# A change to a kernel

A Trainium2 kernel in raw Bass. Each change is traced through the code before it is run; then its result is given, and at the end why.

## The inputs

From the reference program:

~~~python
D_MODEL = 1024
BATCH = 1
SEQ = 1024
DEPTH = 2
CHUNK = 64
Q_BLOCK = 128
HEAD_DIM = 64
EPS = 1e-5
NEG = -1e30
A_HEADS = 4
A_V_DIM = 2 * HEAD_DIM
B_HEADS = 4
B_KV_HEADS = 2
B_GROUP = B_HEADS // B_KV_HEADS
B_WINDOW = 128
B_WIN_CHUNKS = B_WINDOW // CHUNK
C_HEADS = 4
N_ALIBI = A_HEADS + B_HEADS
D_MIX = A_HEADS * A_V_DIM + B_HEADS * HEAD_DIM + C_HEADS * HEAD_DIM
D_FF = 4 * D_MODEL
SPLIT_SIZES = (
    A_HEADS * 2 * HEAD_DIM,
    A_HEADS * 2 * HEAD_DIM,
    A_HEADS * A_V_DIM,
    B_HEADS * HEAD_DIM,
    B_KV_HEADS * HEAD_DIM,
    B_KV_HEADS * HEAD_DIM,
    C_HEADS * HEAD_DIM,
    C_HEADS * HEAD_DIM,
    C_HEADS * HEAD_DIM,
    C_HEADS,
)
D_IN = sum(SPLIT_SIZES)
kernel_name = "hybrid_diff_swa_sink_fox_block"
_drawn_inputs = setup_inputs
def setup_inputs(seed: int = 0) -> dict:
    key = jax.random.key(seed)
    ks = jax.random.split(key, 13)
    nrm = jax.random.normal
    f32 = jnp.float32
    x = nrm(ks[0], (BATCH, SEQ, D_MODEL), f32)
    w_in = nrm(ks[1], (DEPTH, D_MODEL, D_IN), f32) * D_MODEL ** -0.5
    a_lambda = 0.1 * nrm(ks[2], (DEPTH, 4, HEAD_DIM), f32)
    a_subln = 1.0 + 0.02 * nrm(ks[3], (DEPTH, A_V_DIM), f32)
    b_sinks = 0.5 * nrm(ks[4], (DEPTH, B_HEADS), f32)
    c_fbias = 3.0 + 0.5 * nrm(ks[5], (DEPTH, C_HEADS), f32)
    w_out = nrm(ks[6], (DEPTH, D_MIX, D_MODEL), f32) * D_MIX ** -0.5
    g_mix = 1.0 + 0.02 * nrm(ks[7], (DEPTH, D_MODEL), f32)
    g_mlp = 1.0 + 0.02 * nrm(ks[8], (DEPTH, D_MODEL), f32)
    w_up = nrm(ks[9], (DEPTH, D_MODEL, D_FF), f32) * D_MODEL ** -0.5
    w_down = nrm(ks[10], (DEPTH, D_FF, D_MODEL), f32) * D_FF ** -0.5
    g_final = 1.0 + 0.02 * nrm(ks[11], (D_MODEL,), f32)
    return {"x": x, "w_in": w_in, "a_lambda": a_lambda, "a_subln": a_subln, "b_sinks": b_sinks,
            "c_fbias": c_fbias, "w_out": w_out, "g_mix": g_mix, "g_mlp": g_mlp,
            "w_up": w_up, "w_down": w_down, "g_final": g_final}
def setup_inputs(seed=0):
    import zlib
    import numpy as np
    out = dict(_drawn_inputs(seed))
    spreads = {}
    factors = {'a_subln': 4.618, 'b_sinks': 37.517, 'g_final': 23.147, 'c_fbias': 22.976, 'g_mlp': 4.792}
    for name, (base, spread) in spreads.items():
        noise = np.random.default_rng([zlib.crc32(name.encode()), seed]).standard_normal(out[name].shape)
        drawn = base * np.exp(spread * noise) if base else spread * noise
        out[name] = __import__('jax').numpy.asarray(drawn.astype(out[name].dtype))
    for name, factor in factors.items():
        out[name] = (out[name] * factor).astype(out[name].dtype)
    return out
~~~

## The kernel

This version passes the check below. Parts that the changes do not touch are left out, as marked.

~~~python
import math
from contextlib import ExitStack
import numpy as np
import concourse.bass as bass
from concourse import mybir
F32 = mybir.dt.float32
F32R = mybir.dt.float32r
ALU = mybir.AluOpType
ACT = mybir.ActivationFunctionType
AX = mybir.AxisListType
P = 128
BANK = 512
KB = 1024
class Half:
    def __init__(self, index, step, units, slab=None, side=0):
        self.index, self.step, self.units, self.slab, self.side = index, step, units, slab, side
        self.blocks = sum(n for _, _, n in units)
        self.last = False
        self.used = None
        self.frees = 0
class Slot:
    def __init__(self, step, first, half):
        self.step, self.first, self.half = step, first, half
        self.values = None
        self.pieces, self.ends, self.ended, self.split = [], None, None, []
        self.turns_v = None
        self.summed = None
        self.unfold = None
        self.stored = None
        self.exps = []
        self.second = False
def hybrid_encoder(nc, x, w_in, a_lambda, a_subln, b_sinks, c_fbias, w_out, g_mix, g_mlp,
                   w_up, w_down, g_final, out):
    _, S, D = x.shape
    DEPTH = w_in.shape[0]
    HD = a_lambda.shape[2]
    AH, BH, CH = 4, b_sinks.shape[1], c_fbias.shape[1]
    F = w_up.shape[2]
    CHUNK = 64
    EPS = 1e-5
    NEG = -1e30
    NC = D // P
    NQ = S // P
    GROUPS = F // D
    assert (S, D, HD, F) == (1024, 1024, 64, 4096) and NC == 8 and NQ == 8 and DEPTH == 2
    OFF_AK = AH * 2 * HD
    OFF_AV = 2 * OFF_AK
    OFF_BQ = OFF_AV + AH * 2 * HD
    OFF_BK = OFF_BQ + BH * HD
    OFF_BV = OFF_BK + BH * HD // 2
    OFF_CQ = OFF_BV + BH * HD // 2
    OFF_CK = OFF_CQ + CH * HD
    OFF_CV = OFF_CK + CH * HD
    OFF_CF = OFF_CV + CH * HD
    D_IN = OFF_CF + CH
    assert D_IN == w_in.shape[2]
    F_ROW = P - CH
    ORDER = [("B", 0), ("B", 1), ("C", 0), ("C", 1), ("A", 0), ("A", 1), ("A", 2), ("A", 3)]
    PAIRS = len(ORDER)
    FIRST_A = 4
    SLOPE_A = [2.0 ** (-8.0 * (2 * h + 1) / (AH + BH)) for h in range(AH)]
    SLOPE_B = [2.0 ** (-8.0 * (2 * h + 2) / (AH + BH)) for h in range(BH)]
    SLOPES = [(SLOPE_B[n], SLOPE_B[2 + n]) if g == "B" else (1.0, 1.0) if g == "C" else (SLOPE_A[n],) * 2
              for g, n in ORDER]
    Q, K, V_ = 0, 1, 2
    SLABS = [None, (0, Q), (0, K), (0, V_), (1, Q), (2, K), (2, Q), (2, V_)]
    for p in range(3, PAIRS):
        SLABS += [(p, Q), (p, K), (p, V_)]
    IN = len(SLABS)
    OUT = IN
    EXTRA = IN + 4
    LATE = 6
    NPARTIAL = 4
    OFIN = [4, 5, 0, 1, 6, 2, 7, 3]
    FINAL_OUT_PS = [0, 1, 3, 0, 1, 3, 0, 1]
    NPLAIN = 2
    NP = (F // P - NPLAIN) // 2
    NFFN = NPLAIN + GROUPS * NC
    LOADS = IN + 9 + NFFN
    DONE = IN + 8 + NFFN
    EVACS = IN + NPARTIAL + 8 + NFFN
    FFN_LOAD, FFN_DONE, FFN_EVAC = IN + 9, IN + 8, IN + NPARTIAL + 8
    NSPLIT = IN - 1
    NTURNS = sum(1 for s in SLABS if s and s[1] == V_)
    def slab_of(p, kind):
        return SLABS.index((0 if ORDER[p][0] == "B" and kind != Q else p, kind))
    def q_slot(p):
        return p % 2
    def kv_slot(p):
        return 0 if ORDER[p][0] == "B" else (p + 1) % 2
    def chunk_of(slab):
        return (slab + NC // 2) % NC
    NT = PAIRS * NQ
    def window(t):
        p, i = t // NQ, t % NQ
        blocks = min(i + 1, 2) if ORDER[p][0] == "B" else i + 1
        return i + 1 - blocks, blocks
    def phases(t):
        return 1 if window(t)[1] <= 4 else 2
    PHASE0 = [sum(phases(u) for u in range(t)) for t in range(NT + 1)]
    NPHASE = PHASE0[NT]
    PIECES = {0: [2] * 8, 1: [3, 3, 2, 3, 3, 2, 0, 4], 2: [2, 2, 3, 3, 2, 4, 4, 4], 3: [4, 3, 3, 2, 2, 3, 3, 4],
              4: [4, 3, 3, 2, 3, 3, 2, 4], 5: [4, 3, 3, 2, 3, 3, 2, 4], 6: [4, 3, 3, 2, 3, 3, 2, 3],
              7: [3, 3, 3, 2, 2, 2, 3, 3]}
    MIX_AT = {53: [0, 1], 54: [2, 3], 55: [4, 5], 61: [6]}
    SCALE_AT = {FIRST_A * NQ + 2 * NQ + 3: (0, 2), FIRST_A * NQ + 3 * NQ + 2: (2, 3)}
    halves, slots = [], []
    def add_half(step, units, slab=None, side=0):
        halves.append(Half(len(halves), step, units, slab, side))
        return halves[-1]
# ... lines 111 to 134 left out
    MIX_LAST = [add_half(None, [(0, 4 * side, 4)], NC - 1, side) for side in range(2)]
    NHALF = len(halves)
# ... lines 137 to 147 left out
    NUSED = used
# ... lines 149 to 169 left out
    def folds(t):
        return ORDER[t // NQ][0] == "C"
    def load_of(done):
        return done if done < EXTRA else done + 1
# ... lines 174 to 208 left out
    def load_done(n):
        return n if n < EXTRA else n - 1
    FINAL_PS = (0, 1, 3)
    H = S // 2
    PROD = 7
    P1, P5, P6, P2, P7, P3, P4 = range(PROD)
    T1, T2, T3, T4 = range(4)
    C11, C22, C12, C21 = range(4)
    DOWN_PS = 0 if NP % 2 else 2
    U_ORDER = [4, 5, 6, 7, 0, 1, 2, 3]
    x_rows = x[0].rearrange("(b p) d -> p b d", p=P)
    out_rows = out[0].rearrange("(b p) d -> p b d", p=P)
    x_saved = nc.dram_tensor("x_saved", (P, NC, S), F32, kind="Internal").ap()
    cum_saved = nc.dram_tensor("cum_saved", (DEPTH, CH * S), F32, kind="Internal").ap()
    u_saved = nc.dram_tensor("u_saved", (F // P, P, S), F32, kind="Internal").ap()
    with ExitStack() as ctx:
        def sem(name):
            return ctx.enter_context(nc.semaphore(name))
        base = (nc.sbuf_base + 31) // 32 * 32
        def place(name, shape, offset, dtype=F32):
            return nc.alloc_sbuf_tensor_at(name, shape, dtype, offset=base + offset)
        W_AT, REGION_AT, PT_AT = 0, (20 * KB, 84 * KB), 148 * KB
        RMS_AT, TMP_AT, GATE_AT, X_AT, T_AT = 156 * KB, 160 * KB, 164 * KB, 168 * KB, 200 * KB
# ... lines 232 to 279 left out
        def small(name, shape, dtype=F32):
            t = place(name, shape, cursor[0], dtype)
            cursor[0] += (4 * int(np.prod(shape[1:])) + 31) // 32 * 32
            assert base + cursor[0] <= nc.sbuf_usable_end
            return t
# ... lines 285 to 291 left out
        NPAR = (2 * DEPTH + 1) * NC
# ... lines 293 to 317 left out
        ps = [ctx.enter_context(nc.psum_tensor(f"ps{i}", [P, 2 * BANK], F32)) for i in range(4)]
# ... lines 319 to 321 left out
        slab_done = sem("slab_done")
# ... lines 323 to 371 left out
        setup_pe = sem("setup_pe")
        par_loaded = sem("par_loaded")
        bc_loaded = sem("bc_loaded")
        out_done = sem("out_done")
        t_scaled = sem("t_scaled")
        t_made = sem("t_made")
        t_hi_done = sem("t_hi_done")
        t_split = sem("t_split")
        a_loaded = [sem(f"a_loaded{i}") for i in range(2)]
        a_summed = sem("a_summed")
        a_hi_done = sem("a_hi_done")
        a_split = sem("a_split")
        product = sem("product")
        c_copied = sem("c_copied")
        c_read = sem("c_read")
        c_added = sem("c_added")
        u_squared = sem("u_squared")
        ring_stored = [sem(f"ring_stored{i}") for i in range(2)]
        c_stored = [sem(f"c_stored{b}") for b in range(4)]
        u_loaded = [sem(f"u_loaded{i}") for i in range(4)]
        u_hi_done = sem("u_hi_done")
        block = ctx.enter_context(nc.Block())
        def w_dram(matrix, l):
            return matrix[l].rearrange("(c p) n -> p c n", p=P)
        def w_slot(l, done):
            return (DONE * l + done) % 2
        def bank_of(l, half):
            return (NHALF * l + half.index) % 2
        def pair_bank(n, which):
            if n % 2 == 0:
                return ps[2][:, 0:BANK] if which == "Z" else ps[3][:, 0:BANK] if which == "X" else ps[3][:, BANK:2 * BANK]
            return ps[1][:, 0:BANK] if which == "Z" else ps[0][:, 0:BANK] if which == "X" else ps[0][:, BANK:2 * BANK]
        def products(l, n, i):
            return PROD * (NP * l + n) + i + 1
        def free_slot(engine, l, n, i):
            if n:
                engine.wait_ge(product, products(l, n - 1, i))
            elif i == P6:
                engine.wait_ge(ring_stored[0], 16 * (NPLAIN // 2) * (l + 1))
            elif i == P7:
                engine.wait_ge(ring_stored[1], 16 * (NPLAIN // 2) * (l + 1))
            elif i in (P1, P2):
                engine.wait_ge(slab_done, DONE * l + FFN_DONE + NPLAIN - 1)
            elif i in (P3, P4):
                engine.wait_ge(slab_done, DONE * l + FFN_DONE + NPLAIN)
        def a_source(l, i):
            first, second = slice(0, P), slice(P, 2 * P)
            return {P1: a_raw[:, 0, :, first], P2: a_raw[:, 1, :, first], P4: a_raw[:, 1, :, second],
                    P5: s_sum[l][0][:], P6: s_sum[l][1][:], P7: s_sum[l][2][:], P3: s_sum[l][3][:]}[i]
        def at_slab(half):
            return slice(half.side * BANK, (half.side + 1) * BANK)
        @block.sync
        def _(sp):
# ... lines 425 to 434 left out
            def load(l, n, parts):
                if LOADS * l or not isinstance(n, int) or n:
                    sp.wait_ge(w_split, LOADS * l + n)
                for dst, src in parts:
                    sp.dma_start(dst, src).then_inc(w_loaded, 16)
            def halves_of(src):
                h = NC // 2
                return [(w_raw[:, h:NC], src[:, h:NC]), (w_raw[:, 0:h], src[:, 0:h])]
            for l in range(DEPTH):
                win = w_dram(w_in, l)
                def load_proj(s):
                    if s == 0:
                        return load(l, s, halves_of(win[:, :, D_IN - P:D_IN]))
                    p, kind = SLABS[s]
                    grp, n = ORDER[p]
                    if grp == "B" and kind == Q:
                        at = OFF_BQ + HD * n
                        return load(l, s, [(w_raw[:, :, g * HD:(g + 1) * HD],
                                            win[:, :, at + 2 * HD * g:at + 2 * HD * g + HD]) for g in range(2)])
                    c0 = {"A": (0, OFF_AK, OFF_AV), "B": (OFF_BQ, OFF_BK, OFF_BV), "C": (OFF_CQ, OFF_CK, OFF_CV)}[grp][kind]
                    c0 += 0 if grp == "B" else P * n
                    load(l, s, halves_of(win[:, :, c0:c0 + P]))
# ... lines 457 to 466 left out
                def load_out(k):
                    load(l, OUT + k if k < 4 else OUT + k + 1, halves_of(wo[:, :, k * P:(k + 1) * P]))
                def restore(c):
                    sp.wait_ge(turned, NHALF * l + mix_ready[c])
                    sp.dma_start(xt[:, c], x_saved[:, c]).then_inc(x_back[c], 16)
# ... lines 472 to 488 left out
                def load_a(n, h):
                    if n == 0:
                        sp.wait_ge(ss_done, 2 * l + 1)
                        sp.wait_ge(last_done, NPARTIAL * (l + 1))
                        if l:
                            sp.wait_ge(a_split, products(l - 1, NP - 1, P4))
                    else:
                        sp.wait_ge(a_split, products(l, n - 1, P6 if h == 0 else P4))
                    at = (NPLAIN + 2 * n) * P
                    sp.dma_start(a_raw[:, h], up_pair[h, :, :, at:at + 2 * P]).then_inc(a_loaded[h], 16)
                def store_ring(m):
                    sp.wait_ge(u_squared, (NPLAIN + 4 * NP) * l + m + 1)
                    sp.dma_start(u_saved[m], ring[m % 2][:]).then_inc(ring_stored[m % 2], 16)
                def store_block(n, b):
                    sp.wait_ge(u_squared, (NPLAIN + 4 * NP) * l + NPLAIN + 4 * n + b + 1)
                    m, side = NPLAIN + 2 * n + (b in (C21, C22)), H * (b in (C12, C22))
                    sp.dma_start(u_saved[m, :, side:side + H], c_block[l][b][:]).then_inc(c_stored[b], 16)
                def load_u(g, q):
# ... lines 507 to 509 left out
                    elif g == 0 and q < 4:
                        sp.wait_ge(product, products(l, NP - 1, P6 if q == 2 else P7))
                    else:
                        sp.wait_ge(u_split, count - 3)
# ... lines 514 to 519 left out
                def load_down(k):
                    load(l, FFN_LOAD + NPLAIN + k, halves_of(down[k // NC, k % NC]))
# ... lines 522 to 542 left out
                load_u(0, 2)
                sp.wait_ge(product, products(l, NP - 1, P5))
                load_down(0)
                store_block(NP - 1, C11)
# ... lines 547 to 583 left out
            def norm_squares(n):
                for k in range(NC):
                    pool.wait_ge(squared, NC * n + k + 1)
                    if k == 0:
                        if n:
                            pool.wait_ge(ss_done, n)
                        nc.gpsimd.tensor_tensor(sq_sum[:], ring[0][:], ones[:, 0:1].to_broadcast([P, S]),
                                                ALU.mult).then_inc(sq_added, 1)
                    else:
                        pool.wait_ge(sq_added, NC * n + k)
                        nc.gpsimd.tensor_tensor(sq_sum[:], sq_sum[:], ring[k % 2][:], ALU.add).then_inc(sq_added, 1)
            for l in range(DEPTH):
                def low_weights(n):
                    pool.wait_ge(w_hi_done, LOADS * l + n + 1)
                    j = w_slot(l, load_done(n))
                    for c in range(0, NC, 2):
                        low = nc.gpsimd.tensor_tensor(w_lo[:, j, c:c + 2], w_raw[:, c:c + 2], w_hi[:, j, c:c + 2].bitcast(F32),
                                                      ALU.subtract)
                    low.then_inc(w_split, 1)
                def scale_head(n):
                    pool.wait_ge(o_inv_done, 3 * l + (1 if n < 2 else 2))
                    for b in range(0, NQ, 2):
                        o = o_out[:, FIRST_A + n, b * P:(b + 2) * P].rearrange("p (b e) -> p b e", e=P)
                        scaled = nc.gpsimd.tensor_tensor(o, o, o_inv[:, n * NQ + b:n * NQ + b + 2].unsqueeze(2)
                                                         .to_broadcast([P, 2, P]), ALU.mult)
                    scaled.then_inc(o_scaled, 1)
# ... lines 610 to 626 left out
        def _(act):
            A = nc.scalar
            def split_load(l, n):
                act.wait_ge(w_loaded, 32 * LOADS * l + 32 * n + 32)
                if n == EXTRA:
                    A.activation(xw_hi[:].rearrange("p i k n -> p (i k) n"), w_raw[:, 0:2 * NPARTIAL],
                                 ACT.Copy).then_inc(w_hi_done, 1)
                    return
                d = load_done(n)
                if DONE * l + d > 1:
                    act.wait_ge(slab_done, DONE * l + d - 1)
                A.activation(w_hi[:, w_slot(l, d)], w_raw[:], ACT.Copy).then_inc(w_hi_done, 1)
            def prepare(n, k, c, h_hi, gain, square=True):
                A.activation(h_hi[:, c], xt[:, c], ACT.Copy,
                             scale=param[:, bass.ds(gain, 1)]).then_inc(h_hi_done, 1)
                if square:
                    if NC * n + k >= 2:
                        act.wait_ge(sq_added, NC * n + k - 1)
                    A.activation(ring[k % 2][:], xt[:, c], ACT.Square).then_inc(squared, 1)
            def spill(c):
                act.dma_start(x_saved[:, c], xt[:, c]).then_inc(x_spilled, 16)
            def root_mean_square(n):
                act.wait_ge(ss_done, n + 1)
                A.activation(rms_col[:], ps[2][:, 0:NQ], ACT.Sqrt, bias=eps[:, 0:1], scale=1.0 / D).then_inc(rms_done, 1)
            def rms_to_rows(n):
                act.wait_ge(rms_spread, n + 1)
                A.activation(inv_rms[:], ps[2][:], ACT.Copy).then_inc(rms_out, 1)
# ... lines 654 to 656 left out
            def first_squares(b):
                if b == 0:
                    for i in range(4):
                        act.wait_ge(x_loaded[i], 16)
                A.activation(first_sq[:, b], first_rows[:, b], ACT.Square, accum_out=row_sq[:, b:b + 1])
# ... lines 662 to 672 left out
            for l in range(DEPTH):
# ... lines 674 to 756 left out
                def rms_of_heads(n0, n1):
                    act.wait_ge(o_var, 3 * l + (1 if n0 == 0 else n0))
                    A.activation(o_inv[:, n0 * NQ:n1 * NQ], o_inv[:, n0 * NQ:n1 * NQ], ACT.Sqrt).then_inc(o_rms, 1)
# ... lines 760 to 789 left out
                def scale_t(c):
                    A.activation(t_raw[l][:, T3, c], xt[:, c, H:S], ACT.Copy,
                                 scale=param[:, 2 * NC * l + NC + c:2 * NC * l + NC + c + 1]).then_inc(t_scaled, 1)
                def t_high(i):
                    act.wait_ge(t_made, 8 * l + 4 + (T1, T3, T2, T4).index(i) + 1)
                    A.activation(t_hi[l][:, i], t_raw[l][:, i], ACT.Copy).then_inc(t_hi_done, 1)
                def square_ring(m):
                    act.wait_ge(evacuated, EVACS * l + FFN_EVAC + m + 1)
                    A.activation(ring[m % 2][:], ring[m % 2][:], ACT.Square).then_inc(u_squared, 1)
                def square_block(n, b):
                    act.wait_ge(c_added, 4 * (NP * l + n) + b + 1)
                    A.activation(c_block[l][b][:], c_block[l][b][:], ACT.Square).then_inc(u_squared, 1)
                def copy_out(n, i):
                    b, bank, sign = {P1: (C11, "X", 1.0), P5: (C22, "Z", -1.0), P6: (C12, "X", 1.0)}[i]
                    act.wait_ge(product, products(l, n, i))
                    if NP * l + n:
                        act.wait_ge(c_stored[b], 16 * (NP * l + n))
                    if n == 0:
                        act.wait_ge(slab_done, DONE * l + FFN_DONE + NPLAIN)
                    A.activation(c_block[l][b][:], pair_bank(n, bank), ACT.Copy, scale=sign).then_inc(c_copied, 1)
                def a_high(n, i):
                    free_slot(act, l, n, i)
                    if i in (P1, P2, P4):
                        act.wait_ge(a_loaded[0 if i == P1 else 1], 16 * (NP * l + n + 1))
                    else:
                        act.wait_ge(a_summed, 4 * (NP * l + n) + (P5, P6, P7, P3).index(i) + 1)
                    A.activation(a_hi[l][i][:], a_source(l, i), ACT.Copy).then_inc(a_hi_done, 1)
                def down_high(k):
                    act.wait_ge(w_loaded, 32 * (LOADS * l + FFN_LOAD + NPLAIN + k + 1))
                    if k < 2:
                        act.wait_ge(product, products(l, NP - 1, P2 if k == 0 else P4))
                    else:
                        act.wait_ge(slab_done, DONE * l + FFN_DONE + NPLAIN + k - 1)
                    A.activation(w_hi[:, w_slot(l, FFN_DONE + NPLAIN + k)], w_raw[:], ACT.Copy).then_inc(w_hi_done, 1)
                def u_high(g, q):
                    c = U_ORDER[q]
                    act.wait_ge(u_loaded[q % 4], 16 * ((GROUPS * NC * l + NC * g + q) // 4 + 1))
                    if g == 0:
                        act.wait_ge(product, products(l, NP - 1, P3 if c >= NC // 2 else P4))
                        if c < NC // 2:
                            for b in range(4):
                                act.wait_ge(c_stored[b], 16 * NP * (l + 1))
                    else:
                        act.wait_ge(slab_done, DONE * l + FFN_DONE + NPLAIN + NC * (g - 1))
                    A.activation(wide_hi[(l + 1 + g) % 2][:, c], stage[q % 4][:], ACT.Copy).then_inc(u_hi_done, 1)
                for c in range(NC // 2):
                    scale_t(c)
                root_mean_square(2 * l)
                t_high(T1)
                rms_to_rows(2 * l + 1)
                a_high(0, P1)
                t_high(T2)
                square_ring(0)
                t_high(T3)
                a_high(0, P5)
                a_high(0, P6)
                square_ring(1)
                a_high(0, P2)
                t_high(T4)
                copy_out(0, P1)
                copy_out(0, P5)
                a_high(0, P7)
                a_high(0, P3)
                a_high(0, P4)
                for n in range(NP - 1):
                    if n:
                        copy_out(n, P1)
                    a_high(n + 1, P1)
                    if n:
                        copy_out(n, P5)
                    copy_out(n, P6)
                    a_high(n + 1, P5)
                    a_high(n + 1, P6)
                    square_block(n, C11)
                    a_high(n + 1, P2)
                    a_high(n + 1, P7)
                    square_block(n, C22)
                    a_high(n + 1, P3)
                    square_block(n, C12)
                    a_high(n + 1, P4)
                    square_block(n, C21)
                copy_out(NP - 1, P1)
                copy_out(NP - 1, P5)
                copy_out(NP - 1, P6)
                square_block(NP - 1, C11)
                down_high(0)
# ... lines 876 to 915 left out
        def _(dve):
            V = nc.vector
# ... lines 918 to 939 left out
            def split_load(l, n):
                dve.wait_ge(w_hi_done, LOADS * l + n + 1)
                j = w_slot(l, load_done(n))
                V.tensor_tensor(w_lo[:, j], w_raw[:], w_hi[:, j].bitcast(F32), ALU.subtract).then_inc(w_split, 1)
            def h_low(count, hi, lo, c, gain):
                dve.wait_ge(h_hi_done, count)
                V.scalar_tensor_tensor(out=lo[:, c], in0=xt[:, c], scalar=param[:, gain:gain + 1],
                                       in1=hi[:, c].bitcast(F32), op0=ALU.mult, op1=ALU.subtract).then_inc(h_split, 1)
            def invert_rms(n):
                dve.wait_ge(rms_done, n + 1)
                V.reciprocal(rms_col[:], rms_col[:]).then_inc(rms_inverted, 1)
# ... lines 951 to 975 left out
            for l in range(DEPTH):
# ... lines 977 to 979 left out
                def evacuate(s):
                    dve.wait_ge(slab_done, DONE * l + s + 1)
                    if s > 1:
                        dve.wait_ge(split_done, NSPLIT * l + s - 1)
                    p, kind = SLABS[s]
                    src = ps[s % 2 if s < 4 else 1]
                    if kind == Q:
                        e = V.scalar_tensor_tensor(out=part[:], in0=src[:], scalar=q_scale[:, p:p + 1], in1=inv_rms[:],
                                                   op0=ALU.mult, op1=ALU.mult)
                    else:
                        e = V.tensor_tensor(part[:], src[:], inv_rms[:], ALU.mult)
                    e.then_inc(evacuated, 1)
# ... lines 992 to 1006 left out
                dve.wait_ge(rms_out, 2 * l + 1)
                dve.wait_ge(slab_done, DONE * l + 1)
                V.tensor_tensor(cum[96:P], ps[0][96:P], inv_rms[96:P], ALU.mult).then_inc(evacuated, 1)
                evacuate(1)
# ... lines 1011 to 1023 left out
                def lambdas():
                    dve.wait_ge(setup_act, 1)
                    for n in range(DEPTH):
                        lam_init = 0.8 - 0.6 * math.exp(-0.3 * n)
                        V.tensor_tensor(neg_lam[:, n:n + 1], lam_dot[:, 2 * n + 1:2 * n + 2], lam_dot[:, 2 * n:2 * n + 1],
                                        ALU.subtract)
                        V.drain()
                        V.tensor_scalar(neg_lam[:, n:n + 1], neg_lam[:, n:n + 1], -lam_init, None, ALU.add)
                    V.drain()
# ... lines 1033 to 1084 left out
                def invert_sums(t):
                    c = (2 * t) % 8
                    dve.wait_ge(exp_done, 2 * NT * l + 2 * t + 2)
                    if ORDER[t // NQ][0] == "B":
                        V.tensor_tensor(row_sum[:, c:c + 2], row_sum[:, c:c + 2], sink_exp[:, c:c + 2], ALU.add)
                        V.drain()
                    V.reciprocal(inv_sum[:, c:c + 2], row_sum[:, c:c + 2]).then_inc(inv_ready, 1)
# ... lines 1092 to 1104 left out
                def fold_values(t):
                    dve.wait_ge(pt_used, NUSED * l + max(h.used + 1 for h in halves if h.step == t))
                    at = BANK * (t % 2)
                    V.tensor_reduce(fold[:], ps[3][:, at:at + 4 * P].rearrange("p (m h q) -> p m q h", m=2, h=2), AX.X,
                                    ALU.add).then_inc(folded, 1)
# ... lines 1110 to 1127 left out
                def variances(n0, n1):
                    dve.wait_ge(o_squared, NQ * AH * l + NQ * n1)
                    h = slice(n0 * NQ, n1 * NQ)
                    V.scalar_tensor_tensor(out=o_inv[:, h], in0=a_sum[:, h], scalar=EPS, in1=a_sum[:, h],
                                           op0=ALU.mult, op1=ALU.mult)
                    V.drain()
                    V.scalar_tensor_tensor(out=o_inv[:, h], in0=o_sq[:, h], scalar=1.0 / P, in1=o_inv[:, h],
                                           op0=ALU.mult, op1=ALU.add).then_inc(o_var, 1)
                def invert_heads(n0, n1):
                    dve.wait_ge(o_rms, 3 * l + (1 if n0 == 0 else n0))
                    V.reciprocal(o_inv[:, n0 * NQ:n1 * NQ], o_inv[:, n0 * NQ:n1 * NQ]).then_inc(o_inv_done, 1)
                def add_out(k):
                    dve.wait_ge(x_back[k], 16 * (l + 1))
                    dve.wait_ge(slab_done, DONE * l + OUT + k + 1)
                    V.tensor_tensor(xt[:, k], ps[1][:], xt[:, k], ALU.add).then_inc(evacuated, 1)
                dve.wait_ge(x_spilled, 16 * NC * (l + 1))
# ... lines 1144 to 1191 left out
                for f, c in enumerate(OFIN):
# ... lines 1193 to 1196 left out
                    else:
                        dve.wait_ge(slab_done, DONE * l + OUT + c + 1)
                    V.tensor_tensor(xt[:, c], ps[FINAL_OUT_PS[f]][:], xt[:, c], ALU.add).then_inc(evacuated, 1)
                    h_low(2 * NC * l + NC + f + 1, h_hi, h_lo, c, 2 * NC * l + NC + c)
# ... lines 1201 to 1205 left out
                def make_t(k):
# ... lines 1207 to 1212 left out
                    t.then_inc(t_made, 1)
                    V.drain()
                    for c in pair:
                        t = V.scalar_tensor_tensor(out=raw[:, T3, c], in0=xt[:, c + 4, H:S], scalar=gain[:, c + 4:c + 5],
                                                   in1=raw[:, T3, c], op0=ALU.mult, op1=ALU.subtract)
                    t.then_inc(t_made, 1)
                    for c in pair:
                        t = V.scalar_tensor_tensor(out=raw[:, T2, c], in0=xt[:, c + 4, H:S], scalar=gain[:, c + 4:c + 5],
                                                   in1=raw[:, T1, c], op0=ALU.mult, op1=ALU.add)
                    t.then_inc(t_made, 1)
                    V.drain()
                    for c in pair:
                        t = V.scalar_tensor_tensor(out=raw[:, T4, c], in0=xt[:, c + 4, 0:H], scalar=gain[:, c + 4:c + 5],
                                                   in1=raw[:, T2, c], op0=ALU.mult, op1=ALU.subtract)
                    t.then_inc(t_made, 1)
                def t_low(i):
                    dve.wait_ge(t_hi_done, 4 * l + i + 1)
                    V.tensor_tensor(t_lo[l][:, i], t_raw[l][:, i], t_hi[l][:, i].bitcast(F32), ALU.subtract).then_inc(t_split, 1)
                def hidden(m):
                    dve.wait_ge(slab_done, DONE * l + FFN_DONE + m + 1)
                    if m >= 2:
                        dve.wait_ge(ring_stored[m % 2], 16 * ((NPLAIN * l + m) // 2))
                    V.scalar_tensor_tensor(out=ring[m % 2][:], in0=ps[m % 2][:], scalar=0.0, in1=inv_rms[:], op0=ALU.max,
                                           op1=ALU.mult).then_inc(evacuated, 1)
                def sum_a(n, k):
                    a11, a12 = a_raw[:, 0, :, 0:P], a_raw[:, 1, :, 0:P]
                    a21, a22 = a_raw[:, 0, :, P:2 * P], a_raw[:, 1, :, P:2 * P]
                    s1, s2, s3, s4 = [t[:] for t in s_sum[l]]
                    out, x, y, op = [(s1, a21, a22, ALU.add), (s2, s1, a11, ALU.subtract), (s3, a11, a21, ALU.subtract),
                                     (s4, s2, a12, ALU.subtract)][k]
                    if k == 0:
                        for h in range(2):
                            dve.wait_ge(a_loaded[h], 16 * (NP * l + n + 1))
                        if n == 0:
                            dve.wait_ge(slab_done, DONE * l + FFN_DONE + NPLAIN)
                    V.tensor_tensor(out, x, y, op).then_inc(a_summed, 1)
                def a_low(n, i):
                    dve.wait_ge(a_hi_done, products(l, n, i))
                    V.tensor_tensor(a_lo[l][i][:], a_source(l, i), a_hi[l][i][:].bitcast(F32),
                                    ALU.subtract).then_inc(a_split, 1)
                def add_block(n, b):
                    i, bank, copies, op = {C11: (P2, "Y", 1, ALU.add), C22: (P7, "X", 2, ALU.add), C12: (P3, "Z", 3, ALU.subtract)}[b]
                    dve.wait_ge(c_copied, 3 * (NP * l + n) + copies)
                    dve.wait_ge(product, products(l, n, i))
                    V.tensor_tensor(c_block[l][b][:], c_block[l][b][:], pair_bank(n, bank), op).then_inc(c_read, 1)
                def rectify(n, b):
                    rms = inv_rms[:, H * (b in (C12, C22)):H * (b in (C12, C22)) + H]
                    src = c_block[l][b][:]
                    if b == C21:
                        dve.wait_ge(product, products(l, n, P4))
                        if NP * l + n:
                            dve.wait_ge(c_stored[b], 16 * (NP * l + n))
                        src = pair_bank(n, "X")
                    V.scalar_tensor_tensor(out=c_block[l][b][:], in0=src, scalar=0.0, in1=rms, op0=ALU.max,
                                           op1=ALU.mult).then_inc(c_added, 1)
                def down_low(k):
                    dve.wait_ge(w_hi_done, LOADS * l + FFN_LOAD + NPLAIN + k + 1)
                    z = w_slot(l, FFN_DONE + NPLAIN + k)
                    V.tensor_tensor(w_lo[:, z], w_raw[:], w_hi[:, z].bitcast(F32), ALU.subtract).then_inc(w_split, 1)
                def u_low(g, q):
                    c, r = U_ORDER[q], (l + 1 + g) % 2
                    dve.wait_ge(u_hi_done, GROUPS * NC * l + NC * g + q + 1)
                    V.tensor_tensor(wide_lo[r][:, c], stage[q % 4][:], wide_hi[r][:, c].bitcast(F32),
                                    ALU.subtract).then_inc(u_split, 1)
                def add_down(k):
                    dve.wait_ge(slab_done, DONE * l + FFN_DONE + NPLAIN + k + 1)
                    c = k % NC
                    V.tensor_tensor(xt[:, c], ps[DOWN_PS + k % 2][:], xt[:, c], ALU.add).then_inc(evacuated, 1)
                make_t(0)
                invert_rms(2 * l + 1)
                make_t(1)
                V.drain()
                dve.wait_ge(rms_out, 2 * l + 2)
                hidden(0)
                t_low(T1)
                a_low(0, P1)
                t_low(T2)
                sum_a(0, 0)
                V.drain()
                sum_a(0, 1)
                a_low(0, P5)
                hidden(1)
                sum_a(0, 2)
                V.drain()
                sum_a(0, 3)
                a_low(0, P6)
                a_low(0, P2)
                t_low(T3)
                a_low(0, P7)
                a_low(0, P3)
                t_low(T4)
                a_low(0, P4)
                for n in range(NP):
                    ahead = n + 1 < NP
                    if ahead:
                        a_low(n + 1, P1)
                        sum_a(n + 1, 0)
                        V.drain()
                        sum_a(n + 1, 1)
                        a_low(n + 1, P5)
                    add_block(n, C11)
                    if ahead:
                        sum_a(n + 1, 2)
                    V.drain()
                    if ahead:
                        sum_a(n + 1, 3)
                    rectify(n, C11)
                    if ahead:
                        a_low(n + 1, P6)
                        a_low(n + 1, P2)
                    add_block(n, C22)
                    V.drain()
                    rectify(n, C22)
                    if ahead:
                        a_low(n + 1, P7)
                    else:
                        down_low(0)
                    add_block(n, C12)
                    V.drain()
                    rectify(n, C12)
                    if ahead:
                        a_low(n + 1, P3)
                    else:
                        u_low(0, 0)
                    rectify(n, C21)
                    if ahead:
                        a_low(n + 1, P4)
                for q in range(1, 7):
                    u_low(0, q)
# ... lines 1342 to 1354 left out
            invert_rms(2 * DEPTH)
            V.drain()
            for c in range(NC):
                dve.wait_ge(y_turned, c + 1)
# ... lines 1359 to 1361 left out
        def _(pe):
            T = nc.tensor
            def turn(src, dst, count, done):
                for b in range(count):
                    tr = T.transpose(dst[:, b * P:(b + 1) * P], src[:, b * P:(b + 1) * P], ident)
                tr.then_inc(done, 1)
            def sum_squares(n):
                pe.wait_ge(sq_added, NC * n + NC)
                for b in range(NQ):
                    mm = T.matmul(ps[2][:, b:b + 1], sq_sum[:, b * P:(b + 1) * P], ones[:], start=True, stop=True)
                mm.then_inc(ss_done, 1)
            def spread_rms(n):
                pe.wait_ge(rms_inverted, n + 1)
                for b in range(NQ):
                    mm = T.matmul(ps[2][:, b * P:(b + 1) * P], rms_col[:, b:b + 1].to_broadcast([P, P]), ident,
                                  start=True, stop=True)
                mm.then_inc(rms_spread, 1)
            def accumulate(p, w0, w1, h0, h1, start, stop):
                for n, (w, h) in enumerate(((w0, h0), (w0, h1), (w1, h0))):
                    for t in range(S // BANK):
                        mm = T.matmul(ps[p][:, bass.ts(t, BANK)], w, h[:, bass.ts(t, BANK)],
                                      start=(start and n == 0), stop=(stop and n == 2))
                return mm
# ... lines 1385 to 1387 left out
            def turn_x(c):
                if c % 2 == 0:
                    pe.wait_ge(x_loaded[c // 2], 16)
                if c >= 2:
                    pe.wait_ge(x_ready, c - 1)
                for b in range(NQ):
                    tr = T.transpose(ps[2 + c % 2][:, b * P:(b + 1) * P], first_rows[:, b, c * P:(c + 1) * P], ident_raw[:])
                tr.then_inc(x_turned, 1)
            for l in range(DEPTH):
# ... lines 1397 to 1400 left out
                def piece(s, c, p):
                    j = w_slot(l, s)
                    mm = accumulate(p, w_hi[:, j, c], w_lo[:, j, c], h_hi[:, c], h_lo[:, c], c == 0, c == NC - 1)
                    if c == NC - 1:
                        mm.then_inc(slab_done, 1)
                def project(s):
                    pe.wait_ge(w_split, LOADS * l + s + 1)
                    if EVACS * l + s > 1:
                        pe.wait_ge(evacuated, EVACS * l + s - 1)
                    for c in range(NC):
                        if s == 1 and c == NC // 2:
                            spread_rms(2 * l)
                        if s == 0:
                            pe.wait_ge(h_split, 2 * NC * l + c + 1)
                        piece(s, c, s % 2)
# ... lines 1416 to 1438 left out
                def scores(t, ph):
# ... lines 1440 to 1454 left out
                    if masked:
                        for j in range(2):
                            mm = T.matmul(ps[0][:, BANK * j + key1 - key0 - P:BANK * j + key1 - key0], ident_r[:], causal[:],
                                          start=False, stop=True)
                    mm.then_inc(scored, 1)
                def dense(pieces):
                    for s, c in pieces:
# ... lines 1462 to 1481 left out
                        if c == LATE - 1:
                            mm.then_inc(slab_done, 1)
                def turn_half(half):
                    if NHALF * l + half.index > 1:
# ... lines 1486 to 1505 left out
                def values(half):
# ... lines 1507 to 1517 left out
                    if grp == "C":
                        for j, b0, n in half.units:
                            o = ps[3][:, BANK * (t % 2) + 2 * P * j:BANK * (t % 2) + 2 * P * (j + 1)]
                            for b in range(b0, b0 + n):
# ... lines 1522 to 1524 left out
                                at += 1
                        mm.then_inc(pt_used, 1)
                        return
                    for j, b0, n in half.units:
                        o = ps[3][:, BANK * (t % 2) + 2 * w * j:BANK * (t % 2) + 2 * w * (j + 1)]
                        e = slice(0, P) if grp == "A" else slice(j * HD, (j + 1) * HD)
                        for b in range(b0, b0 + n):
# ... lines 1532 to 1535 left out
                            at += 1
                    mm.then_inc(pt_used, 1)
                def turn_values(t):
                    pe.wait_ge(folded, 2 * NQ * l + t - 2 * NQ + 1)
                    at = BANK * (t % 2)
                    for j in range(2):
                        tr = T.transpose(ps[3][:, at + P * j:at + P * (j + 1)], fold[:, j * P:(j + 1) * P], ident)
                    tr.then_inc(unfolded, 1)
                def out_piece(k, slab, p, start, stop):
                    j = w_slot(l, OUT + k)
                    return accumulate(p, w_hi[:, j, chunk_of(slab)], w_lo[:, j, chunk_of(slab)], wide_hi[here][:, slab],
                                      wide_lo[here][:, slab], start, stop)
# ... lines 1548 to 1587 left out
                pe.wait_ge(pt_split, NHALF * (l + 1))
                out_piece(4, NC - 1, 0, False, True).then_inc(slab_done, 1)
                out_piece(5, NC - 1, 1, False, True).then_inc(slab_done, 1)
                for f, k in enumerate(OFIN):
                    if f < 2:
                        continue
# ... lines 1594 to 1598 left out
                    if k < NPARTIAL:
                        for i in range(2):
                            mm = accumulate(p, xw_hi[:, i, k], xw_lo[:, i, k], wide_hi[here][:, LATE + i],
                                            wide_lo[here][:, LATE + i], i == 0, i == 1)
                        mm.then_inc(last_done, 1)
                        continue
                    pe.wait_ge(w_split, LOADS * l + OUT + k + 2)
                    for slab in range(NC):
                        mm = out_piece(k, slab, p, slab == 0, slab == NC - 1)
                    mm.then_inc(slab_done, 1)
                f_hi, f_lo = wide_hi[there], wide_lo[there]
                def up(m, between=None):
                    pe.wait_ge(w_split, LOADS * l + FFN_LOAD + 1 + m)
                    pe.wait_ge(evacuated, EVACS * l + FFN_EVAC - 1 + m)
                    z = w_slot(l, FFN_DONE + m)
                    for n, c in enumerate(OFIN):
                        if n == NC // 2 and between:
                            between()
                        if m == 0:
                            pe.wait_ge(h_split, 2 * NC * l + NC + n + 1)
                        mm = accumulate(m % 2, w_hi[:, z, c], w_lo[:, z, c], f_hi[:, c], f_lo[:, c], n == 0, n == NC - 1)
                    mm.then_inc(slab_done, 1)
                def multiply(n, i, bank, h_hi, h_lo, start):
                    pe.wait_ge(a_split, products(l, n, i))
                    out = pair_bank(n, bank)
                    for c in range(NC // 2):
                        w0, w1 = a_hi[l][i][:, c], a_lo[l][i][:, c]
                        for k, (w, h) in enumerate(((w0, h_hi), (w0, h_lo), (w1, h_hi))):
                            mm = T.matmul(out, w, h[:, c], start=(start and c == 0 and k == 0),
                                          stop=(c == NC // 2 - 1 and k == 2), skip_group_check=not start)
                    mm.then_inc(product, 1)
                def pair(n):
                    done = NP * l + n
                    first, second, lower, upper = slice(0, H), slice(H, S), slice(0, NC // 2), slice(NC // 2, NC)
                    tt_hi, tt_lo = t_hi[l], t_lo[l]
                    if n == 0:
                        pe.wait_ge(rms_out, 2 * l + 2)
                    if n == 1:
                        pe.wait_ge(evacuated, EVACS * l + FFN_EVAC + NPLAIN)
                    if n >= 2:
                        pe.wait_ge(c_added, 4 * (done - 2) + 4)
                    multiply(n, P1, "X", f_hi[:, lower, first], f_lo[:, lower, first], True)
                    if n == 0:
                        pe.wait_ge(t_split, 4 * l + 1)
                    multiply(n, P5, "Z", tt_hi[:, T1], tt_lo[:, T1], True)
                    if n == 0:
                        pe.wait_ge(t_split, 4 * l + 2)
                    pe.wait_ge(c_copied, 3 * done + 1)
                    multiply(n, P6, "X", tt_hi[:, T2], tt_lo[:, T2], False)
                    multiply(n, P2, "Y", f_hi[:, upper, first], f_lo[:, upper, first], True)
                    pe.wait_ge(c_copied, 3 * done + 3)
                    if n == 0:
                        pe.wait_ge(t_split, 4 * l + 3)
                    multiply(n, P7, "X", tt_hi[:, T3], tt_lo[:, T3], False)
                    multiply(n, P3, "Z", f_hi[:, upper, second], f_lo[:, upper, second], False)
                    if n == 0:
# ... lines 1655 to 1657 left out
                def down(k):
# ... lines 1659 to 1663 left out
                    else:
                        pe.wait_ge(evacuated, EVACS * l + FFN_EVAC + NPLAIN + k - 1)
                    z = w_slot(l, FFN_DONE + NPLAIN + k)
                    for n, c in enumerate(U_ORDER):
                        if k % NC == 0:
                            pe.wait_ge(u_split, GROUPS * NC * l + NC * g + n + 1)
                        mm = accumulate(DOWN_PS + k % 2, w_hi[:, z, c], w_lo[:, z, c], u_hi[:, c], u_lo[:, c], n == 0, n == NC - 1)
                    mm.then_inc(slab_done, 1)
                up(0)
                sum_squares(2 * l)
# ... lines 1674 to 1687 left out
_INS = ["x", "w_in", "a_lambda", "a_subln", "b_sinks", "c_fbias", "w_out", "g_mix", "g_mlp", "w_up", "w_down", "g_final"]
def kernel(**inputs):
# ... lines 1690 to 1693 left out
    for name in _INS:
        a = np.ascontiguousarray(inputs[name])
        arrays[f"in_{name}_dram"] = a
        args.append(nc.dram_tensor(f"in_{name}_dram", a.shape, mybir.dt.from_np(a.dtype), kind="ExternalInput").ap())
    shape = inputs["x"].shape
    args.append(nc.dram_tensor("out_0_dram", shape, F32, kind="ExternalOutput").ap())
# ... lines 1700 to 1703 left out
~~~

## The check

Each version is built for the chip and then run in the instruction-level simulator with its race detector on. The run must end, and the outputs must be finite and agree with the reference within bounds. A version can fail by a data race, a semaphore race, a deadlock, NaN or inf, wrong values, a read of memory that it has not written, or a refusal by the build. The simulator fills memory that was never written with NaN and refuses most reads of bytes that still belong to an earlier tile.

## Change 1, to the kernel above

~~~diff
--- before.py
+++ after.py
@@ -384,6 +384,7 @@
         product = sem("product")
         c_copied = sem("c_copied")
         c_read = sem("c_read")
+        h_spent = sem("h_spent")
         c_added = sem("c_added")
         u_squared = sem("u_squared")
         ring_stored = [sem(f"ring_stored{i}") for i in range(2)]
@@ -840,24 +841,25 @@
                 a_high(0, P1)
                 t_high(T2)
                 square_ring(0)
+                a_high(0, P5)
                 t_high(T3)
-                a_high(0, P5)
                 a_high(0, P6)
+                a_high(0, P2)
                 square_ring(1)
-                a_high(0, P2)
+                copy_out(0, P1)
                 t_high(T4)
-                copy_out(0, P1)
+                a_high(0, P7)
                 copy_out(0, P5)
-                a_high(0, P7)
                 a_high(0, P3)
                 a_high(0, P4)
+                copy_out(0, P6)
                 for n in range(NP - 1):
                     if n:
                         copy_out(n, P1)
                     a_high(n + 1, P1)
                     if n:
                         copy_out(n, P5)
-                    copy_out(n, P6)
+                        copy_out(n, P6)
                     a_high(n + 1, P5)
                     a_high(n + 1, P6)
                     square_block(n, C11)
@@ -1244,7 +1246,7 @@
                         for h in range(2):
                             dve.wait_ge(a_loaded[h], 16 * (NP * l + n + 1))
                         if n == 0:
-                            dve.wait_ge(slab_done, DONE * l + FFN_DONE + NPLAIN)
+                            dve.wait_ge(h_spent, l + 1)
                     V.tensor_tensor(out, x, y, op).then_inc(a_summed, 1)
                 def a_low(n, i):
                     dve.wait_ge(a_hi_done, products(l, n, i))
@@ -1286,16 +1288,15 @@
                 hidden(0)
                 t_low(T1)
                 a_low(0, P1)
-                t_low(T2)
                 sum_a(0, 0)
                 V.drain()
                 sum_a(0, 1)
                 a_low(0, P5)
-                hidden(1)
+                t_low(T2)
                 sum_a(0, 2)
-                V.drain()
                 sum_a(0, 3)
                 a_low(0, P6)
+                hidden(1)
                 a_low(0, P2)
                 t_low(T3)
                 a_low(0, P7)
@@ -1304,25 +1305,36 @@
                 a_low(0, P4)
                 for n in range(NP):
                     ahead = n + 1 < NP
-                    if ahead:
+                    if ahead and n:
                         a_low(n + 1, P1)
                         sum_a(n + 1, 0)
                         V.drain()
                         sum_a(n + 1, 1)
                         a_low(n + 1, P5)
                     add_block(n, C11)
-                    if ahead:
+                    if ahead and n:
                         sum_a(n + 1, 2)
                     V.drain()
-                    if ahead:
+                    if ahead and n:
                         sum_a(n + 1, 3)
                     rectify(n, C11)
-                    if ahead:
+                    if ahead and n:
                         a_low(n + 1, P6)
                         a_low(n + 1, P2)
                     add_block(n, C22)
                     V.drain()
                     rectify(n, C22)
+                    if ahead and n == 0:
+                        a_low(n + 1, P1)
+                        sum_a(n + 1, 0)
+                        V.drain()
+                        sum_a(n + 1, 1)
+                        a_low(n + 1, P5)
+                        sum_a(n + 1, 2)
+                        V.drain()
+                        sum_a(n + 1, 3)
+                        a_low(n + 1, P6)
+                        a_low(n + 1, P2)
                     if ahead:
                         a_low(n + 1, P7)
                     else:
@@ -1611,12 +1623,14 @@
                     pe.wait_ge(w_split, LOADS * l + FFN_LOAD + 1 + m)
                     pe.wait_ge(evacuated, EVACS * l + FFN_EVAC - 1 + m)
                     z = w_slot(l, FFN_DONE + m)
-                    for n, c in enumerate(OFIN):
+                    for n, c in enumerate(range(NC) if m == NPLAIN - 1 else OFIN):
                         if n == NC // 2 and between:
                             between()
                         if m == 0:
                             pe.wait_ge(h_split, 2 * NC * l + NC + n + 1)
                         mm = accumulate(m % 2, w_hi[:, z, c], w_lo[:, z, c], f_hi[:, c], f_lo[:, c], n == 0, n == NC - 1)
+                        if m == NPLAIN - 1 and c == NC // 2 - 1:
+                            mm.then_inc(h_spent, 1)
                     mm.then_inc(slab_done, 1)
                 def multiply(n, i, bank, h_hi, h_lo, start):
                     pe.wait_ge(a_split, products(l, n, i))
~~~

### Trace

1. The hunks, in the diff's order:
   - New semaphore `h_spent`.
   - ACT prologue: `a_high(0, P5)` precedes `t_high(T3)`, `a_high(0, P2)` precedes `square_ring(1)`, `copy_out(0, P1)` precedes `t_high(T4)`, `a_high(0, P7)` precedes `copy_out(0, P5)`, and `copy_out(0, P6)` is issued before the loop, with the loop's copy guarded by `if n`.
   - `sum_a` at n=0 waits on `h_spent >= l + 1` in place of `slab_done`.
   - DVE prologue: `t_low(T2)` moves behind `a_low(0, P5)`, `hidden(1)` moves behind `a_low(0, P6)`, and the `V.drain()` between `sum_a(0, 2)` and `sum_a(0, 3)` is deleted.
   - DVE loop: at n=0 the look-ahead for pair 1 moves behind `rectify(n, C22)`.
   - PE `up(m)`: for m = 1 the chunks run 0..7 in order, and chunk 3 increments `h_spent`.

2. Counts on ACT. `a_low` waits `a_hi_done >= products(l, n, i)`, so `a_high` must run P1, P5, P6, P2, P7, P3, P4. The new prologue runs exactly that order. `t_high` still runs T1, T2, T3, T4. `c_copied` counts P1, P5, P6 as 1, 2, 3 for pair 0, and for n >= 1 the loop or its tail supplies three each. Every pair gets three copies, so these counts hold.

3. `h_spent`. In `up(1)`, NPLAIN - 1 = 1, so the order is range(8). `c == NC // 2 - 1` is chunk 3, whose last matmul increments once per layer: 1 after layer 0 and 2 after layer 1, against waits of 1 and 2. The `slab_done` increment is on chunk 7's matmul, a different instruction. `up(0)` keeps OFIN with its `h_split` counts n+1. Start and stop flags follow n, not c, so accumulation stays whole. The Trainium skill's TensorE page states that matmuls complete in program order, so the increment covers chunks 0 to 3.

4. Are the `s_sum` bytes free at `h_spent`? Their placement is left out. The products read `f_hi[:, lower, first]`, `[upper, first]` and `[upper, second]`, never `[lower, second]`. An overlay on the lower chunks' second half would fit a wait for chunks 0..3. `copy_out` at n=0, which writes `c_block`, keeps the full `slab_done` wait. The printed lines show no conflict, and the placement itself cannot be settled.

5. Could the ACT order deadlock?
   - `copy_out(0, P1)` needs product 1, which needs `a_split` 1 and the second `rms_out`, both issued earlier.
   - `square_ring(1)` needs `hidden(1)`. On DVE that follows `a_low(0, P6)`, which needs `a_high(0, P6)`, issued on ACT before `square_ring(1)`.
   - `a_high(0, P6)` waits for `ring_stored[0]`, fed by `square_ring(0)` ahead of it.
   - `a_high(0, P7)` needs `ring_stored[1]`, after `square_ring(1)`.
   - `copy_out(0, P5)` needs product 2, from `t_split` 1 and `a_split` 2.
   - `copy_out(0, P6)` needs product 3, from `t_split` 2, `a_split` 3 and `c_copied` 1.

   All of these precede it; no cycle appears.

6. The loop at n=0. `add_block(0, C11)` needs `c_copied` 1 and P2. `add_block(0, C22)` needs `c_copied` 2 and P7, and PE's P7 waits `c_copied` 3, now issued ahead of the loop. Then `a_low(1, P1)` meets `a_high(1, P1)`. `a_high(1, P5)` waits for `sum_a(1, 0)`, which does not depend on any later ACT step. `square_block(0, C11)` comes after `a_high(1, P6)` and finds `c_added` 1 done. The moved block keeps both its drains. At a middle trip, n=1, and at the last trip, the order is the old one.

7. Does moving `hidden(1)` disturb the banks? It reads ps[1] and writes ring[1]. Pair 0 uses ps[2] and ps[3]. Pair 1, which uses ps[0] and ps[1], waits `evacuated ... + NPLAIN`, so `hidden(1)` is ordered before it. `a_high(0, P7)` waits `ring_stored[1]`. That closes.

8. The deleted drain. `sum_a(0, 1)` is `(s2, s1, a11, subtract)` and writes s2. `sum_a(0, 3)` is `(s4, s2, a12, subtract)` and reads s2. The new DVE order is drain, `sum_a(0, 1)`, `a_low(0, P5)`, `t_low(T2)`, `sum_a(0, 2)`, `sum_a(0, 3)`. Is the read of s2 ordered behind its write by any remaining wait?
   - `a_low(0, P5)` waits `a_hi_done` 2. `a_high(0, P5)` waits `a_summed >= 4 * 0 + 0 + 1`, so it covers `sum_a(0, 0)` only.
   - `t_low(T2)` waits `t_hi_done` 2, issued on ACT before `a_high(0, P5)`, so it covers nothing later.
   - `sum_a` waits on `a_loaded` and `h_spent` only when k == 0; `sum_a(0, 2)` and `sum_a(0, 3)` wait on nothing.
   - `a_high(0, P6)` waits `a_summed` 2, which does cover s2. Its DVE reader `a_low(0, P6)` stands after `sum_a(0, 3)`, too late.

   No semaphore or drain orders the pair, in either layer.

9. Do the intervening instructions order it? The Trainium skill's VectorE page says the automatic pipeline flush does not make a same-engine read-after-write safe. It also reports that one intervening op removed the stale read on silicon, so the chip may return right numbers here. That is a timing observation, not an ordering. The code drains the same dependence elsewhere even with instructions between: `sum_a(n + 1, 1)`, `a_low`, `sum_a(n + 1, 2)`, `V.drain()`, `sum_a(n + 1, 3)` in the moved block, and T1 to T2 in `make_t`. A detector that asks for a wait or a drain finds s2 unordered.

10. The bodies of `down`, `load_u`, parts of `pair` and `make_t`, and the placements are left out; nothing rests on them. Counts, deadlock and banks close on the printed lines. The remaining fault is the s2 write and read in the DVE prologue, present on every schedule in layer 0 first. The forecast is a data race reported on s2; the main doubt is whether the detector accepts three intervening DVE instructions as an order.

Verdict before the run: it fails with a data race (chance of passing: 20 in 100).

### Result

The version failed with a data race.

~~~text
RaceCondition: Single-core race (core 0)
READ(s_sum0_1_114) without proper synchronization with prior op WRITE(s_sum0_1_114) which is DVE instruction #1072, but this READ is only synchronized with DVE instructions through #1071.
Prior Instruction I-7369 : DVE TensorTensor out=[dt.float32@s_sum0_1_114_set:[[512, 128], [1, 512]]] in=[dt.float32@s_sum0_0_113_set:[[512, 128], [1, 512]], dt.float32@a_raw_89_set:[[2048, 128], [256, 4], [1, 128]]] op=AluOpType.subtract  update:S[a_summed]++1
Current Instruction I-7375 : DVE TensorTensor out=[dt.float32@s_sum0_3_116_set:[[512, 128], [1, 512]]] in=[dt.float32@s_sum0_1_114_set:[[512, 128], [1, 512]], dt.float32@a_raw_89_set+1024:[[2048, 128], [256, 4], [1, 128]]] op=AluOpType.subtract  update:S[a_summed]++1
~~~

## Trying a fix

Step 8 found it: DVE instruction #1072, I-7369, is `sum_a(0, 1)` writing `s_sum0_1_114`, and I-7375 is `sum_a(0, 3)` reading it, synchronized only through #1071. The deleted prologue `V.drain()` must return between `sum_a(0, 2)` and `sum_a(0, 3)`; the moved loop block keeps its drains.

~~~diff
--- before.py
+++ after.py
@@ -1295,4 +1295,5 @@
                 t_low(T2)
                 sum_a(0, 2)
+                V.drain()
                 sum_a(0, 3)
                 a_low(0, P6)
~~~

The restored drain completes `sum_a(0, 1)` before `sum_a(0, 3)` reads its result, in both layers, and changes no semaphore count. The new orders on ACT, DVE and PE stay. A second fault could hide behind the first: `h_spent` replaces the full `slab_done` wait, and the placements of `s_sum` and of the P5 operand tiles are left out. The reordered waits otherwise close, so a pass is likely. Chance of passing: 84 in 100.

The patched version passed the check.

The run confirms that the restored `V.drain()` clears the race and that no second fault shows in the check. It does not prove each reordered hunk alone, and the patched version was not run on a chip. The patch cures the fault: it orders the write before the read. It gives up only the deletion of that drain; the new instruction orders and the `h_spent` wait stay. A drain anywhere after `sum_a(0, 1)` and before `sum_a(0, 3)` would order this pair too; the patch puts it back where the passing kernel had it.

## Why change 1 failed

The deciding rule, shown by the message and by the code's own drains, is that program order on DVE does not order a read after a write. In the passing kernel the deleted drain protected this pair. The Trainium skill's VectorE page agrees that the automatic flush does not make it safe, but measured that one intervening DVE op removes the stale read. Three stand here, so likely only the checker objects.

The trace in hindsight. Step 8 decided it: it found the `s2` write and read, and its account of the remaining waits holds. The three intervening DVE instructions of step 10 are `a_low(0, P5)`, `t_low(T2)` and `sum_a(0, 2)`. Step 10's doubt whether the detector accepts them as an order is settled: it does not.

Step 4's "never `[lower, second]`" rests partly on the left-out P4 product in `pair`, and the placement of `s_sum` is unseen. The patched version keeps the `h_spent` wait and passes, so the check raises no fault there. Step 10's "nothing rests on them" is therefore too strong: step 4 rests on the left-out placement and part of `pair`, and the deadlock check of step 5 on the left-out order of the SP and PE calls.

To carry over. When a reordering deletes a `V.drain()` between DVE instructions, list each read after write that it covered and look for a remaining drain between the two, or a wait before the read that covers the write; intervening DVE instructions did not satisfy this race detector.
